# A change to a kernel

A Trainium2 kernel in raw Bass. Each change is traced through the code before it is run; then its result is given, and at the end why.

## The inputs

From the reference program:

~~~python
D_MODEL = 2048
BATCH = 1
SEQ = 256
DEPTH = 1
GRID_W = 64
N_META = 16
EPS = 1e-6
NEG_INF = -1e30
NA_HEADS = 8
NA_HEAD_DIM = 128
NA_WIN_ROWS = 8
NA_WIN_COLS = 16
NA_COL_BLOCK = 16
NA_KEY_COLS = NA_COL_BLOCK + NA_WIN_COLS
MLA_HEADS = 8
MLA_Q_RANK = 512
MLA_KV_RANK = 256
MLA_NOPE_DIM = 128
MLA_ROPE_DIM = 64
MLA_V_DIM = 128
MLA_QK_DIM = MLA_NOPE_DIM + MLA_ROPE_DIM
ROPE_THETA = 10000.0
Q_BLOCK = 128
D_FF = 5632
CONV_W = 3
NA_WIDTH = NA_HEADS * NA_HEAD_DIM
MLA_WIDTH = MLA_HEADS * MLA_V_DIM
D_MIX = NA_WIDTH + MLA_WIDTH
IN_COLS = 3 * NA_WIDTH + MLA_Q_RANK + MLA_KV_RANK + MLA_ROPE_DIM
IN_SPLITS = [NA_WIDTH, 2 * NA_WIDTH, 3 * NA_WIDTH, 3 * NA_WIDTH + MLA_Q_RANK, 3 * NA_WIDTH + MLA_Q_RANK + MLA_KV_RANK]
CONV_WIDTH = 3
CONV_GROUPS = 8
D_CONV = D_MODEL // 2
HGRN_HEADS = 8
HGRN_DK = 128
HGRN_DV = (D_MODEL // 2) // HGRN_HEADS
D_HGRN_K = HGRN_HEADS * HGRN_DK
D_HGRN_V = HGRN_HEADS * HGRN_DV
CHUNK = 64
N_MOD = 6
D_IN = sum(SPLITS)
def setup_inputs(seed=0):
    out = dict(first_inputs(seed))
    for name, value in second_inputs(seed + 1).items():
        if name != "x":
            out[name + "_2"] = value
    return out
def setup_inputs(seed=0):
    import zlib
    import numpy as np
    out = dict(_drawn_inputs(seed))
    spreads = {}
    factors = {'conv_b': 8.0,
     'b_ada_2': 3.462,
     'norm_mix_g_2': 8.0,
     'lb_param_2': 39.951,
     'gnorm_g_2': 200.0,
     'norm_ffn_g_2': 64.0,
     'norm_final_g_2': 21.337}
    for name, (base, spread) in spreads.items():
        noise = np.random.default_rng([zlib.crc32(name.encode()), seed]).standard_normal(out[name].shape)
        drawn = base * np.exp(spread * noise) if base else spread * noise
        out[name] = __import__('jax').numpy.asarray(drawn.astype(out[name].dtype))
    for name, factor in factors.items():
        out[name] = (out[name] * factor).astype(out[name].dtype)
    return out
~~~

## The kernel

This version passes the check below. Parts that the changes do not touch are left out, as marked.

~~~python
from contextlib import ExitStack
import numpy as np
import concourse.bass as bass
from concourse import mybir
F32 = mybir.dt.float32
F32R = mybir.dt.float32r
ALU = mybir.AluOpType
ACT = mybir.ActivationFunctionType
AX = mybir.AxisListType
P = 128
D = 2048
KD = D // P
META = 16
SEQ = 256
T = META + SEQ
HEADS = 8
# ... lines 17 to 22 left out
GRID = 64
SLAB = 2048
ROW_BYTES = 256
LEAD = 4
SLOT = 320
# ... lines 28 to 37 stand in the diff
VEC = {}
NVEC = 0
# ... lines 40 to 46 stand in the diff
NCONST = 0
for _name, _n in CONST_COLS:
    CST[_name] = NCONST
    NCONST += _n
def constants():
    out = np.zeros((P, NCONST), np.float32)
    def put(name, a):
# ... lines 54 to 68 stand in the diff
    ok = (kc[None, :] >= start[:, None]) & (kc[None, :] < start[:, None] + WIN)
    put("namask", np.where(ok, 0.0, NEG).astype(np.float32))
    put("eps", np.full((P, 8), EPS, np.float32))
    return out
def level_masks():
    s = np.arange(P)[:, None]
    t = np.arange(P)[None, :]
# ... lines 76 to 84 left out
NGC = 3
X0, XF, XS, XQ, XKV, XB, XHID, XOC, XOH = "x", "f", "s", "q", "kv", "b", "hid", "oc", "oh"
PAIR = [(0, 128), (128, 128)]
Q0 = META - 2
# ... lines 89 to 92 left out
        self.operand, self.t0, self.t1, self.tiles, self.banks = operand, t0, t1, tiles, banks
        self.slabs, self.use, self.done = [], [], 0
def make_plan():
# ... lines 96 to 98 left out
    def add(key, w, k0, nk, c0, ncols, operand, t0, t1, tiles=PAIR, banks=None):
        if banks is None:
            banks = ([0, 1], [2, 3])[parity[0]]
            parity[0] ^= 1
        banks = banks[:len(tiles)]
        g = Gemm(operand, t0, t1, tiles, banks)
        for b in banks:
            uses[b] += 1
            g.use.append(uses[b])
        step = min(SLAB // ncols, nk)
        for k in range(0, nk, step):
            n = min(step, nk - k)
            g.slabs.append(len(slabs))
            slabs.append((w, k0 + k, k, n, c0, ncols))
        g.done = len(slabs)
        gemms[key] = g
        order.append(key)
# ... lines 116 to 118 left out
    add(("kpe", 0), "w_in", 0, 16, 3840, 64, X0, 0, T, [(0, 64)])
    for o in ORDER:
# ... lines 121 to 127 stand in the diff
            add(("na", p, n), "w_in", 0, 16, 1024 * n + 256 * p, 256, X0, Q0 if n == 0 else 0, T)
    for n, k0, x in (("outb", 8, XB), ("outa", 0, X0)):
# ... lines 130 to 156 left out
SLABS, GEMMS, GEMM_ORDER = make_plan()
def ticks(nk):
    return {c for c in range(nk) if (c + 1) * 4 % nk == 0 or c == nk - 1}
class Lanes:
    def __init__(self):
        self.slow, self.quick, self.named, self.pumps = [], [], {}, {}
    def start(self, name, gen, slow=False, front=False):
        self.named[name] = gen
        self.pumps[gen] = 0
        queue = self.slow if slow else self.quick
        queue.insert(0 if front else len(queue), gen)
# ... lines 168 to 194 left out
    def drain(self, *names):
        while self.running(*names):
            self.pump()
# ... lines 198 to 201 left out
def pause(n):
    for _ in range(n):
        yield
def emit(gen):
# ... lines 206 to 213 stand in the diff
def event(names, name, n):
    return n * len(names) + names.index(name) + 1
# ... lines 216 to 246 left out
def build(nc, A, out):
    ctx = ExitStack()
    with ctx:
# ... lines 250 to 256 left out
        def sb(name, shape, dt=F32):
            t, cursor[0] = at(name, shape, dt, cursor[0])
            cursor[0] = (cursor[0] + 31) // 32 * 32
            return t
        def row_home(offset, place):
            return offset + (place - offset) % ROW_BYTES
        def sem(name):
            return ctx.enter_context(nc.semaphore(name))
# ... lines 265 to 277 left out
        H = sb("H", [P, KD, T])
        cst = sb("cst", [P, NCONST])
        vec = sb("vec", [P, NVEC])
# ... lines 281 to 293 left out
        ps = [ctx.enter_context(nc.psum_tensor(f"ps{i}", [P, 512], F32)) for i in range(8)]
        PX = ps[4:8]
# ... lines 296 to 309 stand in the diff
        mla_end = cursor[0]
        na_sets = [None, [[sb(f"na1{n}{j}", [P, T]) for n in "qkv"] for j in range(2)]]
# ... lines 312 to 315 left out
        lane_vt = [sb(f"vt{j}", [P, 3, P]) for j in range(4)]
        lane_p = [sb(f"lp{j}", [P, T]) for j in range(4)]
        arena_pt = sb("lpt", [P, 3, 2, T - Q0])
        lane_pt = [arena_pt[:, 0], arena_pt[:, 1], at("lpt2", [P, 2, T - Q0], F32, ada_off + 6 * T * 4)[0], arena_pt[:, 2]]
        lane_r = [sb(f"lr{j}", [P, T]) for j in range(4)]
# ... lines 321 to 373 left out
        def V(name, j=0, n=1):
            return vec[:, VEC[name] + j:VEC[name] + j + n]
# ... lines 376 to 382 stand in the diff
        lbm, lbe0, lbe1, lbs, lb, oml = (small[:, 80 + 8 * i:88 + 8 * i] for i in range(6))
        sc_m = float(192) ** -0.5
# ... lines 385 to 451 left out
        def last_use(key, j):
            g = GEMMS[key]
            return s_bank[g.banks[j]], g.use[j]
# ... lines 455 to 466 left out
        s_one, s_kp2, s_gq = sem("one_set"), sem("kpe_squared"), sem("gains_ready")
        s_krp, s_kr = sem("kpe_rotated"), sem("kpe_steps")
        s_lpe = [sem(f"lane_pe{i}") for i in range(4)]
        s_lact = [sem(f"lane_act{i}") for i in range(4)]
# ... lines 471 to 476 stand in the diff
        s_gain_in = sem("mix_gain_landed")
# ... lines 478 to 483 left out
        s_lpool = [sem(f"lane_squares_added{j}") for j in range(2)]
# ... lines 485 to 504 left out
        ROW = 7 * 31
# ... lines 506 to 514 left out
        def sync_program(sp):
# ... lines 516 to 518 left out
            def load_bias(p):
                rpb, mb = spread, A["na_meta_bias"]
                for j in range(2):
                    head = 2 * p + j
# ... lines 523 to 526 left out
                    for r in range(4):
                        src = bass.AP(tensor=rpb.tensor, offset=rpb.offset + head * GRID * ROW + (3 - r) * 31 + 15,
                                      ap=[[ROW - 1, GRID], [31, 4], [1, GRID]])
                        dst = na_bias[j][64 * (r % 2):64 * (r % 2) + 64, r // 2, META:T].rearrange("p (a b) -> p a b", a=4)
                        sp.dma_start(dst, src).then_inc(s_bias[j], 16)
                    for t in range(2):
                        src = bass.AP(tensor=mb.tensor, offset=mb.offset + head * META, ap=[[0, P], [1, META]])
                        sp.dma_start(na_bias[j][:, t, 0:META], src).then_inc(s_bias[j], 16)
            for q in range(4):
# ... lines 536 to 539 left out
                part = slice(back * n // 2, (back + 1) * n // 2)
# ... lines 541 to 562 left out
        def tensor_program(pe):
            lanes = Lanes()
            ada_done = [0]
            def gemm_raw(n, key, sums=None):
# ... lines 567 to 577 left out
                for i in g.slabs:
# ... lines 579 to 581 left out
                    for c in range(nk):
# ... lines 583 to 591 left out
                        for j, (o, w) in enumerate(g.tiles):
                            dst = ps[g.banks[j]][0:w, 0:t1 - t0]
# ... lines 594 to 602 left out
            def gemm(key, ready=None):
# ... lines 604 to 608 left out
                for i in g.slabs:
# ... lines 610 to 613 left out
                    for c in range(nk):
# ... lines 615 to 622 left out
                        for j, (o, w) in enumerate(g.tiles):
                            dst = ps[g.banks[j]][0:w, 0:n]
# ... lines 625 to 631 left out
            def gemm_by_head(key, ready=None):
                g = GEMMS[key]
                x = OPERAND[g.operand]
                (i,) = g.slabs
# ... lines 636 to 643 stand in the diff
                            pe.wait_ge(s_lo, 2 * i + 1)
                        if head == 0 and c == nk // 2:
# ... lines 646 to 652 stand in the diff
                            pe.matmul(dst, h[:, c, o:o + w], x[:, 1, c, g.t0:g.t1], start=False, stop=False)
                            m = pe.matmul(dst, l[:, c, o:o + w], x[:, 0, c, g.t0:g.t1], start=False, stop=(c == nk - 1))
                        if c == nk - 1:
                            m.then_inc((s_part, s_slab)[head], 1)
                        if head == 1 and c in ticks(nk):
# ... lines 658 to 672 left out
            def pair_sums(n):
# ... lines 674 to 678 left out
                for i in range(pairs):
                    pe.wait_ge(s_pd, PAIR_BASE[n] + i + 1)
                    pe.matmul(PX[2][:, 0:m], ones, bufs[i % len(bufs)][0][:, 0:m], start=(i == 0), stop=(i == pairs - 1)).then_inc(s_pp, 1)
            def square_sums(n):
# ... lines 683 to 691 left out
                pe.matmul(bank[:, 0:m], ones, bufs[(count - 3) % len(bufs)][:, 0:m], start=False, stop=False)
                pe.wait_ge(s_sq[who], SQ_ACT[n] + count)
                pe.matmul(bank[:, 0:m], ones, bufs[(count - 2) % len(bufs)][:, 0:m], start=False, stop=True).then_inc(s_ss, 1)
            def latent():
                yield from pause(2)
                pair_sums(N_CQ)
# ... lines 698 to 707 stand in the diff
                yield from pause(2)
                square_sums(n)
# ... lines 710 to 726 left out
            def rstds(lane):
                bank, k2, q2 = PX[lane], lane_r[lane], lane_p[lane]
# ... lines 729 to 731 left out
                m.then_inc(s_lpe[lane], 1)
            def attend(lane, ACT_EV, DVE_EV, n, v, qk, keys_of):
                bank, pb, ptb, pt2, vt = PX[lane], lane_p[lane], lane_pt[lane], lane_r[lane], lane_vt[lane]
                for j, (o, w) in enumerate(KT):
                    m = pe.transpose(bank[0:w, P * j:P * j + P], v[:, o:o + w], ident)
                m.then_inc(s_lpe[lane], 1)
                yield MORE
                yield from pause(PAUSES[0])
                def scores(j):
                    o, w = QT[j]
                    for i, (l, r) in enumerate(qk):
# ... lines 743 to 751 stand in the diff
                    for _ in range(5):
                        yield MORE
                    yield from pause(PAUSES[1] if j < 2 else PAUSES[2])
                    pe.wait_ge(s_ldve[lane], event(DVE_EV, f"nm{j}", n))
# ... lines 756 to 758 left out
                    m.then_inc(s_lpe[lane], 1)
                    yield MORE
                    yield from pause(PAUSES[3])
                    pe.wait_ge(s_lact[lane], event(ACT_EV, f"pt{j}", n))
                    if j < 2:
                        scores(j + 1)
                    else:
                        c = 0 if nk == T else META - Q0
                        pe.matmul(bank[:, 0:T - Q0], vt[:, 2, :], pt2[:, 0:T - Q0], start=True, stop=False)
                        pe.matmul(bank[:, c:T - Q0], vt[:, 0, :], ptb[:, 0, c:T - Q0], start=False, stop=False)
                        pe.matmul(bank[:, c:T - Q0], vt[:, 1, :], ptb[:, 1, c:T - Q0], start=False, stop=True).then_inc(s_lpe[lane], 1)
                    yield MORE
# ... lines 771 to 777 stand in the diff
                yield MORE
# ... lines 779 to 798 stand in the diff
                yield MORE
                yield MORE
                yield from pause(PAUSES[5])
                pe.wait_ge(s_lact[lane], event(NA_ACT, "sq", n))
                yield from attend(lane, NA_ACT, NA_DVE, n, v, [(q, k)], keys_na)
            gemm_raw(N_IN, ("cq", 0))
            gemm_raw(N_IN, ("cq", 1), first_sums)
# ... lines 806 to 816 stand in the diff
                    lanes.drain("mla0", "mla1")
                    lanes.start("mla1", mla(1, p), front=True)
# ... lines 819 to 824 left out
                if o[0] == "v":
                    lanes.drain("na0", "na1")
# ... lines 827 to 833 left out
            lanes.drain("mla0", "mla1")
# ... lines 835 to 965 left out
        def gpsimd_program(pool):
# ... lines 967 to 999 left out
            def latent():
# ... lines 1001 to 1004 left out
            def attend():
                yield MORE
                yield from pause(PAUSES[0])
                for j in range(3):
                    for _ in range(5):
                        yield MORE
                    yield from pause(PAUSES[1] if j < 2 else PAUSES[2])
                    yield MORE
                    yield from pause(PAUSES[3])
                    yield MORE
# ... lines 1015 to 1030 stand in the diff
                pool.wait_ge(s_bias[j], 96 * (p + 1))
                pool.tensor_tensor(na_bias[j][:, :, META:T], na_bias[j][:, :, META:T],
                                   C("namask", 256).unsqueeze(1).to_broadcast([P, 2, 256]), ALU.add).then_inc(s_nab[j], 1)
                yield from pause(PAUSES[4])
# ... lines 1035 to 1039 left out
            def ada():
# ... lines 1041 to 1046 left out
                for lane in range(4):
                    pool.wait_ge(s_lact[lane], event(NA_ACT, "out", 2) if lane < 2 else event(MLA_ACT, "out", 3))
# ... lines 1049 to 1069 left out
            for h in range(HEADS):
                src = bass.AP(tensor=A["na_rpb"].tensor, offset=A["na_rpb"].offset + h * 465 + 4 * 31, ap=[[0, GRID], [1, ROW]])
                pool.dma_start(spread[h].rearrange("(a b) -> a b", a=GRID), src).then_inc(s_spread, 16)
            lanes.start("norm", norm_lows(N_IN))
            for key in (("cq", 0), ("cq", 1), ("ckv", 0)):
# ... lines 1075 to 1080 stand in the diff
                if o[0] == "m":
                    lanes.drain("latent")
                    gemm(("qup", p))
                    lanes.reach(LAST_SCORES, "mla0", "mla1")
                    gemm(("kvup", p))
                    lanes.drain("mla0", "mla1")
# ... lines 1087 to 1090 left out
                if o[0] == "v":
                    lanes.drain("na0", "na1")
                    lanes.start("na1", na(1, p), front=True)
                    lanes.start("na0", na(0, p), front=True)
            lanes.drain("mla0", "mla1")
# ... lines 1096 to 1170 left out
        def scalar_program(act):
            lanes = Lanes()
            halves = [0]
            def split(upto):
                while halves[0] < min(upto, 2 * len(SLABS)):
                    i, h = divmod(halves[0], 2)
                    nk, ncols = SLABS[i][3], SLABS[i][5]
                    part = slice((0, nk // 2)[h] * ncols, (nk // 2, nk)[h] * ncols)
# ... lines 1179 to 1297 left out
            def latent():
# ... lines 1299 to 1318 left out
            def evac(key, j, w, dst, part=0):
                if part:
                    act.wait_ge(s_part, part)
                else:
                    act.wait_ge(s_slab, done(key))
                s, use = last_use(key, j)
                act.activation(dst, ps[GEMMS[key].banks[j]][0:w, 0:GEMMS[key].t1 - GEMMS[key].t0], ACT.Copy).then_inc(s, 1)
            def attend(lane, PE_EV, DVE_EV, n, dst, keys_of):
                bank, pb, ptb, pt2, vt, cc = PX[lane], lane_p[lane], lane_pt[lane], lane_r[lane], lane_vt[lane], lane_c[lane]
                rq = cc[:, 4:7]
                yield MORE
                act.wait_ge(s_lpe[lane], event(PE_EV, "vt", n))
                if n == 0:
                    act.wait_ge(s_vz, 4)
                act.activation(vt[:, 0:2, :], bank[:, 0:256].rearrange("p (a b) -> p a b", a=2), ACT.Copy)
                act.activation(vt[0:META, 2, :], bank[0:META, 256:384], ACT.Copy).then_inc(s_lact[lane], 1)
                yield from pause(PAUSES[0])
                for j, (o, w) in enumerate(QT):
                    nk = keys_of(j)
                    yield MORE
                    yield MORE
                    yield MORE
                    src, p_, sc = bank[0:w, 0:nk], pb[0:w, 0:nk], rq[0:w, j:j + 1]
                    if DVE_EV is NA_DVE:
                        src, sc = p_, 1.0
                    act.wait_ge(s_ldve[lane], event(DVE_EV, f"mx{j}", n))
                    act.activation(p_, src, ACT.Exp, bias=cc[0:w, 0:1], scale=sc, accum_out=cc[0:w, 1:2]).then_inc(s_lact[lane], 1)
                    yield MORE
                    yield MORE
                    yield from pause(PAUSES[1] if j < 2 else PAUSES[2])
                    yield MORE
                    act.wait_ge(s_lpe[lane], event(PE_EV, f"pt{j}", n))
                    if len(key_tiles(nk)) == 3:
                        act.activation(ptb[:, :, o - Q0:o - Q0 + w], bank[:, 0:256].rearrange("p (a b) -> p a b", a=2)[:, :, 0:w], ACT.Copy)
                    act.activation(pt2[0:META, o - Q0:o - Q0 + w], bank[0:META, 256:256 + w], ACT.Copy).then_inc(s_lact[lane], 1)
                    yield from pause(PAUSES[3])
                    yield MORE
                    if j == 2:
                        act.wait_ge(s_lpe[lane], event(PE_EV, "pv", n))
                        act.activation(dst, bank[:, 0:T - Q0], ACT.Copy).then_inc(s_lact[lane], 1)
                    yield MORE
            def rstds(lane, PE_EV, n, size):
                bank, r, rq = PX[lane], lane_r[lane], lane_c[lane][:, 4:7]
                yield MORE
                act.wait_ge(s_lpe[lane], event(PE_EV, "rs", n))
                act.activation(r[:, :], bank[:, 0:T], ACT.Sqrt, bias=eps, scale=1.0 / size).then_inc(s_lact[lane], 1)
                act.activation(rq, bank[:, 400:403], ACT.Sqrt, bias=eps, scale=1.0 / size).then_inc(s_lact[lane], 1)
# ... lines 1366 to 1388 stand in the diff
                act.activation(lane_r[lane][:, :], k[:, :], ACT.Square).then_inc(s_lact[lane], 1)
                yield from pause(PAUSES[4])
                yield from rstds(lane, NA_PE, n, 128)
                yield MORE
                yield from pause(PAUSES[5])
                yield from attend(lane, NA_PE, NA_DVE, n, out_a[:, head, Q0:T], keys_na)
                squares(N_A, head, out_a[:, head, Q0:T], s_lact[lane], event(NA_ACT, "out", n))
            act.dma_start(vec[:, 0:KD], A["vecs"][:, 0:KD]).then_inc(s_gain_in, 16)
            act.dma_start(vec[:, KD:NVEC], A["vecs"][:, KD:NVEC]).then_inc(s_vec, 16)
# ... lines 1398 to 1411 left out
            gemm(("cq", 0))
            gemm(("cq", 1))
# ... lines 1414 to 1436 stand in the diff
                        evac(("kvup", p), 2 * j + 1, P, mla_v[j][:, :], part)
                    gemm_by_head(("qup", p), query_out, ("mla0", "mla1"))
                    gemm_by_head(("kvup", p), key_value_out)
                    lanes.drain("mla0", "mla1")
# ... lines 1441 to 1449 left out
                if o[0] == "v":
                    lanes.drain("na0", "na1")
# ... lines 1452 to 1476 left out
            def ffn(b):
                gc_use = 2 * HALF * (b - 1)
                for f in range(2):
                    for g in range(HALF // 2):
                        gate, up = (b, "gate", f, g), (b, "up", f, g)
# ... lines 1482 to 1493 left out
                        for j in range(2):
                            u = first_use + j
                            gc, src = gct[u % NGC], ps[j]
# ... lines 1497 to 1501 left out
                            if b == 1:
                                if f == 0 and g < 2:
                                    src = ssq["ab"[j]]
# ... lines 1505 to 1653 left out
        def vector_program(dve):
# ... lines 1655 to 1678 left out
                def add(i):
                    x, x1 = bufs[i % len(bufs)]
                    dve.wait_ge(s_pa, PAIR_BASE[n] + i + 1)
                    dve.wait_ge(s_pm, PAIR_BASE[n] + i + 1)
                    dve.tensor_tensor(x[:, 0:m], x[:, 0:m], x1[:, 0:m], ALU.add).then_inc(s_pd, 1)
# ... lines 1684 to 1717 left out
            def query_out(g):
                dve.wait_ge(s_slab, done(("cq", g)))
                dve.wait_ge(s_rr, 1)
                for j in range(2):
                    s, _ = last_use(("cq", g), j)
                    dve.tensor_tensor(cq[:, 2 * g + j, Q0:T], ps[GEMMS[("cq", g)].banks[j]][:, 0:T - Q0], rstd[:, Q0:T], ALU.mult).then_inc(s, 1)
# ... lines 1724 to 1762 left out
            def latent():
# ... lines 1764 to 1786 left out
            def scaled_out(key, j, n, i):
# ... lines 1788 to 1790 left out
                    dve.wait_ge(s_ob, i - 1)
                dve.tensor_tensor(x, ps[GEMMS[key].banks[j]][:, 0:T - Q0], root_of(n)[:, 0:T - Q0], ALU.mult).then_inc(s, 1)
# ... lines 1793 to 1806 stand in the diff
                yield MORE
                yield from pause(PAUSES[0])
                for j, (o, w) in enumerate(QT):
                    nk = keys_of(j)
                    yield MORE
                    src, p_, sc = bank[0:w, 0:nk], pb[0:w, 0:nk], rq[0:w, j:j + 1]
                    dve.wait_ge(s_lpe[lane], event(PE_EV, f"s{j}", n))
                    if bias is not None:
                        dve.scalar_tensor_tensor(out=p_, in0=src, scalar=sc, in1=bias(j), op0=ALU.mult, op1=ALU.add).then_inc(s_ldve[lane], 1)
                        yield MORE
                        dve.wait_ge(s_ldve[lane], event(DVE_EV, f"mr{j}", n))
                        dve.tensor_reduce(cc[0:w, 0:1], p_, AX.X, ALU.max, negate=True).then_inc(s_ldve[lane], 1)
                    else:
                        dve.tensor_reduce(cc[0:w, 3:4], src, AX.X, ALU.max, negate=True).then_inc(s_ldve[lane], 1)
                        yield MORE
                        dve.wait_ge(s_ldve[lane], event(DVE_EV, f"mr{j}", n))
                        dve.tensor_tensor(cc[0:w, 0:1], cc[0:w, 3:4], sc, ALU.mult).then_inc(s_ldve[lane], 1)
                    yield MORE
                    yield MORE
                    dve.wait_ge(s_lact[lane], event(ACT_EV, f"ex{j}", n))
                    dve.reciprocal(cc[0:w, 2:3], cc[0:w, 1:2]).then_inc(s_ldve[lane], 1)
                    yield MORE
                    dve.wait_ge(s_ldve[lane], event(DVE_EV, f"rc{j}", n))
                    dve.tensor_scalar(p_, p_, cc[0:w, 2:3], None, ALU.mult).then_inc(s_ldve[lane], 1)
                    yield from pause(PAUSES[1] if j < 2 else PAUSES[2])
                    yield MORE
                    yield from pause(PAUSES[3])
                    yield MORE
                    yield MORE
            def rstds(lane, ACT_EV, n):
                r, rq = lane_r[lane], lane_c[lane][:, 4:7]
                yield MORE
                yield MORE
                dve.wait_ge(s_lact[lane], event(ACT_EV, "sk", n))
                dve.reciprocal(r[:, :], r[:, :]).then_inc(s_ldve[lane], 1)
                dve.wait_ge(s_lact[lane], event(ACT_EV, "sq", n))
                dve.reciprocal(rq, rq).then_inc(s_ldve[lane], 1)
# ... lines 1844 to 1865 stand in the diff
                q, k, v = sets_of(2 * p + j, j)
                bias = na_bias[j]
                def bias_of(t):
                    return bias[:, t, :] if t < 2 else bias[0:META - Q0, 0, 0:META]
                yield from pause(PAUSES[4])
                yield from rstds(lane, NA_ACT, n)
                dve.wait_ge(s_ldve[lane], event(NA_DVE, "rq", n))
                dve.scalar_tensor_tensor(out=k[:, :], in0=k[:, :], scalar=gq[:, 5:6], in1=lane_r[lane][:, :], op0=ALU.mult, op1=ALU.mult).then_inc(s_ldve[lane], 1)
# ... lines 1874 to 1902 left out
            def gain_of(k, name, groups):
                dst = one_sc[:, 16 * k:16 * k + 16]
# ... lines 1905 to 1909 left out
            def residual(key, j, c, t0, scale=None, old=None):
                s, use = last_use(key, j)
                new = ps[GEMMS[key].banks[j]][:, 0:T - t0]
                dst = H[:, c, t0:T]
                old = dst if old is None else old
                if scale is None:
                    dve.tensor_tensor(dst, new, old, ALU.add).then_inc(s, 1)
                else:
                    dve.scalar_tensor_tensor(out=dst, in0=new, scalar=scale, in1=old, op0=ALU.mult, op1=ALU.add).then_inc(s, 1)
# ... lines 1919 to 1926 left out
            query_out(1)
# ... lines 1928 to 1931 left out
            lanes.start("latent", latent())
# ... lines 1933 to 1942 stand in the diff
            for o in ORDER:
                p = int(o[1])
# ... lines 1945 to 1954 stand in the diff
                    lanes.reach(LAST_SCORES, "mla0", "mla1")
                    gemm(("kvup", p))
                    lanes.drain("mla0", "mla1")
# ... lines 1958 to 1963 left out
                if o[0] == "v":
                    lanes.drain("na0", "na1")
# ... lines 1966 to 1968 left out
            lanes.drain("mla0", "mla1")
# ... lines 1970 to 2013 left out
            def ffn(b):
                gc_use = 2 * HALF * (b - 1)
                for f in range(2):
                    for g in range(HALF // 2):
                        gate, up = (b, "gate", f, g), (b, "up", f, g)
# ... lines 2019 to 2035 left out
                        if b == 1:
                            for j in range(2):
                                u = first_use + j
                                n = HALF * f + 2 * g + j
                                gc, src = gct[u % NGC], ps[j]
                                s, _ = last_use(gate, j)
                                if f == 0 and g < 2:
                                    src, s = ssq["ab"[j]], s_ft
# ... lines 2044 to 2304 left out
_WEIGHTS = ["w_in", "w_q_up", "w_kv_up", "w_out", "w_gate", "w_up", "w_down", "w_ada_2", "w_in_2", "w_conv_out_2",
            "w_hgrn_out_2", "w_o_2", "w_ffn_gate_2", "w_ffn_up_2", "w_ffn_down_2", "na_rpb", "na_meta_bias"]
# ... lines 2307 to 2316 stand in the diff
            "vw0": inputs["conv_w_2"][0, 0], "vw1": inputs["conv_w_2"][0, 1], "vw2": inputs["conv_w_2"][0, 2],
            "lb0": inputs["lb_param_2"][0], "lb1": inputs["lb_param_2"][1], "gnorm_g": inputs["gnorm_g_2"][0],
            "ffn2_g": inputs["norm_ffn_g_2"][0], "fin_g": inputs["norm_final_g_2"], "c": inputs["c_2"][0]}
    flat = np.concatenate([np.asarray(rows[n]) for n, _ in VEC_ROWS])
    a["vecs"] = np.ascontiguousarray(flat.reshape(NVEC, P).T)
# ... lines 2322 to 2329 left out
def kernel(**inputs):
    import concourse.bacc as _bacc
    from concourse.bass_utils import run_bass_kernel_spmd as _run
    inputs = {k: np.asarray(v) for k, v in inputs.items()}
# ... lines 2334 to 2339 left out
~~~

## The check

Each version is built for the chip and then run in the instruction-level simulator with its race detector on. The run must end, and the outputs must be finite and agree with the reference within bounds. A version can fail by a data race, a semaphore race, a deadlock, NaN or inf, wrong values, a read of memory that it has not written, or a refusal by the build. The simulator fills memory that was never written with NaN and refuses most reads of bytes that still belong to an earlier tile.

## Change 1, to the kernel above

~~~diff
--- before.py
+++ after.py
@@ -28,10 +28,10 @@
 SLOTS = 27
 HID_PLANE = HALF * 256 + 64
 ORDER = "q0 m0 k0 v0 q1 m1 k1 v1 m2 q2 k2 v2 m3 q3 k3 v3".split()
-PAUSES = [1, 3, 2, 1, 2, 3, 2]
-LAST_SCORES = PAUSES[4] + PAUSES[5] + PAUSES[6] + PAUSES[0] + 2 * (PAUSES[1] + PAUSES[3]) + 1
+PAUSES = [1, 3, 2, 1, 2, 3]
+LAST_SCORES = PAUSES[4] + PAUSES[5] + PAUSES[0] + 2 * (PAUSES[1] + PAUSES[3]) + 1
 LEVELS = [1, 2, 4, 8, 16, 32, 64]
-VEC_ROWS = [("mix_g", 16), ("na_q_g", 1), ("na_k_g", 1), ("cq_g", 4), ("ckv_g", 2), ("mq_g", 2), ("mk_g", 2),
+VEC_ROWS = [("mix_g", 16), ("na_q_g", 1), ("na_k_g", 1), ("cq_g", 4), ("ckv_g", 2), ("mq_g", 2), ("mk_g", 2), ("mqt_g", 1), ("mkt_g", 1),
             ("na_out_g", 8), ("mla_out_g", 8), ("ffn_g", 16), ("cw0", 44), ("cw1", 44), ("cw2", 44), ("cb", 44),
             ("b_ada", 96), ("mix2_g", 16), ("vw0", 8), ("vw1", 8), ("vw2", 8), ("lb0", 8), ("lb1", 8),
             ("gnorm_g", 1), ("ffn2_g", 16), ("fin_g", 16), ("c", 16)]
@@ -40,7 +40,7 @@
 for _name, _n in VEC_ROWS:
     VEC[_name] = NVEC
     NVEC += _n
-CONST_COLS = [("ident", 128), ("ones", 128), ("eps", 8), ("rot", 64), ("cos", T), ("sin", T), ("namask", 256)]
+CONST_COLS = [("ident", 128), ("ones", 128), ("eps", 8), ("cos", T), ("sin", T), ("namask", 256)]
 FIRST_CONSTS = 264
 FIRST_ADDED = 11
 CST = {}
@@ -54,15 +54,10 @@
         out[:a.shape[0], CST[name]:CST[name] + a.shape[1]] = a
     put("ident", np.eye(P, dtype=np.float32))
     put("ones", np.ones((P, P), np.float32))
-    rot = np.zeros((64, 64), np.float32)
-    for i in range(32):
-        rot[32 + i, i] = -1.0
-        rot[i, 32 + i] = 1.0
-    put("rot", rot)
     inv = np.float32(10000.0) ** (-np.arange(0, 64, 2, dtype=np.float32) / np.float32(64))
     ang = np.arange(T, dtype=np.float32)[None, :] * inv[:, None]
-    put("cos", np.concatenate([np.cos(ang), np.cos(ang)], 0).astype(np.float32))
-    put("sin", np.concatenate([np.sin(ang), np.sin(ang)], 0).astype(np.float32))
+    put("cos", np.concatenate([np.cos(ang)] * 4, 0).astype(np.float32))
+    put("sin", np.concatenate([-np.sin(ang), np.sin(ang)] * 2, 0).astype(np.float32))
     qc = np.arange(P) % GRID
     start = np.clip(qc - WIN // 2, 0, GRID - WIN)
     kc = np.arange(SEQ) % GRID
@@ -121,7 +116,7 @@
         p = int(o[1])
         if o[0] == "m":
             banks = ([0, 1, 2, 3], [2, 3, 0, 1])[parity[0]]
-            add(("qup", p), "w_q_up", 0, 4, 384 * p, 384, XQ, Q0, T, [(0, 128), (128, 64), (192, 128), (320, 64)], banks)
+            add(("qup", p), "w_q_up", 0, 4, 384 * p, 384, XQ, Q0, T, [(128 * i, 128) for i in range(3)], banks)
             add(("kvup", p), "w_kv_up", 0, 2, 512 * p, 512, XKV, 0, T, [(128 * i, 128) for i in range(4)], banks)
         else:
             n = "qkv".index(o[0])
@@ -206,8 +201,8 @@
     for _ in gen:
         pass
 MLA_ACT = ["a1", "a2", "a3", "sk", "sq", "vt", "ex0", "pt0", "ex1", "pt1", "ex2", "pt2", "out"]
-MLA_DVE = ["n2", "rk", "rq", "n3", "n4", "ra", "rc", "rt", "mr0", "mx0", "rc0", "nm0", "mr1", "mx1", "rc1", "nm1", "mr2", "mx2", "rc2", "nm2"]
-MLA_PE = ["rs", "rope", "vt", "s0", "pt0", "s1", "pt1", "s2", "pt2", "pv"]
+MLA_DVE = ["rk", "rq", "n3", "n4", "mr0", "mx0", "rc0", "nm0", "mr1", "mx1", "rc1", "nm1", "mr2", "mx2", "rc2", "nm2"]
+MLA_PE = ["rs", "vt", "s0", "pt0", "s1", "pt1", "s2", "pt2", "pv"]
 NA_ACT = ["a1", "a3", "sk", "sq", "vt", "ex0", "pt0", "ex1", "pt1", "ex2", "pt2", "out"]
 NA_DVE = ["rk", "rq", "n3", "mr0", "mx0", "rc0", "nm0", "mr1", "mx1", "rc1", "nm1", "mr2", "mx2", "rc2", "nm2"]
 NA_PE = ["rs", "vt", "s0", "pt0", "s1", "pt1", "s2", "pt2", "pv"]
@@ -296,14 +291,15 @@
         first = [at(f"first{i}", [P, T], F32, arena + 4 * T * i)[0] for i in range(16)]
         cqx = sb("cqx", [P, 2, 4, T], F32R)
         ckvx = sb("ckvx", [P, 2, 2, T], F32R)
-        kpe = sb("kpe", [64, T])
+        kpe = sb("kpe", [P, T])
         kpe2 = sb("kpe2", [64, T])
         shared = cursor[0]
         cq = sb("cq", [P, 4, T])
         ckv = sb("ckv", [P, 2, T])
         cursor[0] = shared
         mla_q = [sb(f"mla_q{i}", [P, T]) for i in range(2)]
-        mla_qr = [sb(f"mla_qr{i}", [P, T]) for i in range(2)]
+        mla_qr = sb("mla_qr", [P, T])
+        mla_qt = sb("mla_qt", [P, T])
         mla_k = [sb(f"mla_k{i}", [P, T]) for i in range(2)]
         mla_kr = [sb(f"mla_kr{i}", [P, T]) for i in range(2)]
         mla_v = [sb(f"mla_v{i}", [P, T]) for i in range(2)]
@@ -376,7 +372,7 @@
         def C(name, n, rows=P):
             return cst[0:rows, CST[name]:CST[name] + n]
         ident, ones, eps = C("ident", P), C("ones", P), C("eps", 1)
-        cos, sin = C("cos", T, 64), C("sin", T, 64)
+        cos, sin = C("cos", T), C("sin", T)
         cact = small[:, 0:16]
         gq = small[:, 32:40]
         one_sc = small[:, 48:80]
@@ -471,6 +467,7 @@
         s_ldve = [sem(f"lane_dve{i}") for i in range(4)]
         s_pad = sem("rotary_padded")
         s_vz = sem("value_rows_zeroed")
+        s_qt, s_qrot = sem("rotary_query_turned"), sem("query_rotated")
         s_rh, s_rl, s_passed = (sem(f"raw_{n}") for n in ("hi", "lo", "chunk_multiplied"))
         s_shh, s_shl = sem("shift_hi"), sem("shift_lo")
         s_f2, s_fadd, s_fsum = sem("first_squared"), sem("first_squares_added"), sem("first_summed")
@@ -636,8 +633,8 @@
                 _, _, _, nk, _, ncols = SLABS[i]
                 h = wh[i % NS][:, 0:nk * ncols].rearrange("p (c n) -> p c n", c=nk)
                 l = wl[i % NS][:, 0:nk * ncols].rearrange("p (c n) -> p c n", c=nk)
-                for head in range(2):
-                    for j in (2 * head, 2 * head + 1):
+                for head, tiles in enumerate(([0, 1], [2, 3][:len(g.tiles) - 2])):
+                    for j in tiles:
                         pe.wait_ge(s_bank[g.banks[j]], g.use[j] - 1)
                     for c in range(nk):
                         if head == 0 and c == 0:
@@ -646,7 +643,7 @@
                             pe.wait_ge(s_lo, 2 * i + 2)
                         if head == 0 and ready is not None:
                             ready(c)
-                        for j in (2 * head, 2 * head + 1):
+                        for j in tiles:
                             o, w = g.tiles[j]
                             dst = ps[g.banks[j]][0:w, 0:g.t1 - g.t0]
                             pe.matmul(dst, h[:, c, o:o + w], x[:, 0, c, g.t0:g.t1], start=(c == 0), stop=False)
@@ -698,10 +695,6 @@
                 yield from pause(3)
                 pair_sums(N_CKV)
                 yield
-            def key_rope():
-                yield from pause(2)
-                pe.wait_ge(s_kr, 1)
-                pe.matmul(PX[1][0:64, 0:T], C("rot", 64, 64), kpe[:, :], start=True, stop=True).then_inc(s_krp, 1)
             def finish(n, *after):
                 while lanes.running(*after):
                     yield
@@ -743,9 +736,11 @@
                         m = pe.matmul(bank[0:w, 0:keys_of(j)], l[:, o:o + w], r[:, 0:keys_of(j)], start=(i == 0), stop=(i == len(qk) - 1))
                     m.then_inc(s_lpe[lane], 1)
                 pe.wait_ge(s_lact[lane], event(ACT_EV, "vt", n))
-                pe.wait_ge(s_ldve[lane], event(DVE_EV, "rt" if DVE_EV is MLA_DVE else "n3", n))
-                if DVE_EV is MLA_DVE and n == 0:
-                    pe.wait_ge(s_pad, 4)
+                pe.wait_ge(s_ldve[lane], event(DVE_EV, "n4" if DVE_EV is MLA_DVE else "n3", n))
+                if DVE_EV is MLA_DVE:
+                    pe.wait_ge(s_qrot, 3 * n + 3)
+                    if n == 0:
+                        pe.wait_ge(s_pad, 2)
                 scores(0)
                 for j, (o, w) in enumerate(QT):
                     nk = keys_of(j)
@@ -771,7 +766,7 @@
                     yield MORE
             def mla(j, p):
                 lane, n = 2 + j, p
-                q, qr, k, kr, v = mla_q[j], mla_qr[j], mla_k[j], mla_kr[j], mla_v[j]
+                q, k, kr, v = mla_q[j], mla_k[j], mla_kr[j], mla_v[j]
                 yield from pause(PAUSES[4])
                 pe.wait_ge(s_lpool[j], 2 * n + 2)
                 rstds(lane)
@@ -779,20 +774,14 @@
                 yield MORE
                 yield MORE
                 yield from pause(PAUSES[5])
-                pe.wait_ge(s_ldve[lane], event(MLA_DVE, "n2", n))
                 pe.wait_ge(s_lact[lane], event(MLA_ACT, "sq", n))
-                if n == 0:
-                    pe.wait_ge(s_pad, 4)
-                pe.matmul(PX[lane][0:64, 0:T - Q0], C("rot", 64), qr[:, Q0:T], start=True, stop=True).then_inc(s_lpe[lane], 1)
-                yield from pause(PAUSES[6])
-                pe.wait_ge(s_ldve[lane], event(MLA_DVE, "ra", n))
-                yield from attend(lane, MLA_ACT, MLA_DVE, n, v, [(q, k), (qr, kr)], lambda j: T)
+                yield from attend(lane, MLA_ACT, MLA_DVE, n, v, [(q, k), (mla_qr, kr)], lambda j: T)
             def na(j, p):
                 lane, n = j, p
                 q, k, v = sets_of(2 * p + j, j)
                 yield from pause(PAUSES[4])
                 if n == 0:
-                    pe.wait_ge(s_kr, 4)
+                    pe.wait_ge(s_kr, 3)
                 pe.wait_ge(s_lact[lane], event(NA_ACT, "a3", n))
                 rstds(lane)
                 yield MORE
@@ -806,11 +795,10 @@
             gemm_raw(N_IN, ("ckv", 0))
             lanes.start("latent", latent())
             gemm(("kpe", 0), normed(N_IN))
-            lanes.start("key_rope", key_rope())
             for o in ORDER:
                 p = int(o[1])
                 if o[0] == "m":
-                    lanes.drain("latent", "key_rope")
+                    lanes.drain("latent")
                     gemm_by_head(("qup", p), normed(N_CQ) if p == 0 else None)
                     lanes.reach(LAST_SCORES, "mla0", "mla1")
                     gemm_by_head(("kvup", p), normed(N_CKV) if p == 0 else None)
@@ -1015,16 +1003,17 @@
                     yield MORE
             def mla(j, p):
                 lane, n = 2 + j, p
-                q2, k2 = lane_p[lane][0:64, Q0:T], lane_r[lane][0:64, :]
+                rows = slice(64 * j, 64 * j + 64)
+                q2, k2 = lane_p[lane][rows, Q0:T], lane_r[lane][0:64, :]
                 pool.wait_ge(s_lact[lane], event(MLA_ACT, "a2", n))
-                pool.tensor_tensor(q2, q2, lane_pt[lane][0:64, :, :].rearrange("p a b -> p (a b)")[:, Q0:T], ALU.add).then_inc(s_lpool[j], 1)
+                pool.tensor_tensor(q2, q2, lane_pt[lane][rows, :, :].rearrange("p a b -> p (a b)")[:, Q0:T], ALU.add).then_inc(s_lpool[j], 1)
+                pool.wait_ge(s_lpool[j], 2 * n + 1)
                 pool.wait_ge(s_lact[lane], event(MLA_ACT, "a3", n))
                 pool.tensor_tensor(k2, k2, kpe2[:, :], ALU.add).then_inc(s_lpool[j], 1)
                 yield from pause(PAUSES[4])
                 for _ in range(3):
                     yield MORE
                 yield from pause(PAUSES[5])
-                yield from pause(PAUSES[6])
                 yield from attend()
                 squares(N_B, 2 * p + j)
             def na(j, p):
@@ -1075,6 +1064,12 @@
                 gemm(key)
             lanes.start("latent", latent())
             gemm(("kpe", 0))
+            pool.wait_ge(*last_use(("kpe", 0), 0))
+            pool.tensor_copy(kpe[64:P, :], kpe[0:64, :]).then_inc(s_krp, 1)
+            for i in range(4):
+                pool.wait_ge(s_krp, i + 1)
+                pool.tensor_copy(lane_r[1][32 * i:32 * i + 32, 0:T], kpe[32 * (i % 2 ^ 1):32 * (i % 2 ^ 1) + 32, :]).then_inc(s_krp, 1)
+            pool.wait_ge(s_krp, 5)
             pool.wait_ge(s_cst2, 16)
             for o in ORDER:
                 p = int(o[1])
@@ -1366,23 +1361,27 @@
                 yield MORE
             def mla(j, p):
                 lane, n, head = 2 + j, p, 2 * p + j
-                sqa, sqb = lane_p[lane], lane_pt[lane][0:64, :, :].rearrange("p a b -> p (a b)")[:, 0:T]
-                for dst, src, key, b in ((sqa[:, Q0:T], mla_q[j][:, Q0:T], "qup", 2 * j), (sqb[:, Q0:T], mla_qr[j][0:64, Q0:T], "qup", 2 * j + 1),
+                rows = slice(64 * j, 64 * j + 64)
+                sqa, sqb = lane_p[lane], lane_pt[lane][rows, :, :].rearrange("p a b -> p (a b)")[:, 0:T]
+                for dst, src, key, b in ((sqa[:, Q0:T], mla_q[j][:, Q0:T], "qup", j), (sqb[:, Q0:T], mla_qr[rows, Q0:T], "qup", 2),
                                          (lane_r[lane][:, :], mla_k[j][:, :], "kvup", 2 * j)):
                     act.wait_ge(*last_use((key, p), b))
                     act.activation(dst, src, ACT.Square).then_inc(s_lact[lane], 1)
+                if p and j == 0:
+                    act.wait_ge(s_qrot, 3 * p)
+                for o in (64 * j, 64 * j + 32):
+                    act.activation(mla_qt[o:o + 32, Q0:T], mla_qr[o ^ 32:(o ^ 32) + 32, Q0:T], ACT.Copy).then_inc(s_qt, 1)
                 yield from pause(PAUSES[4])
                 yield from rstds(lane, MLA_PE, n, 192)
                 yield MORE
                 yield from pause(PAUSES[5])
-                yield from pause(PAUSES[6])
                 yield from attend(lane, MLA_PE, MLA_DVE, n, out_b[:, head, Q0:T], lambda j: T)
                 squares(N_B, head, out_b[:, head, Q0:T], s_lact[lane], event(MLA_ACT, "out", n))
             def na(j, p):
                 lane, n, head = j, p, 2 * p + j
                 q, k, v = sets_of(head, j)
                 if n == 0:
-                    act.wait_ge(s_kr, 4)
+                    act.wait_ge(s_kr, 3)
                 act.wait_ge(*last_use(("na", p, 0), j))
                 act.activation(lane_p[lane][:, Q0:T], q[:, Q0:T], ACT.Square).then_inc(s_lact[lane], 1)
                 act.wait_ge(*last_use(("na", p, 1), j))
@@ -1414,23 +1413,26 @@
             gemm(("ckv", 0))
             lanes.start("latent", latent())
             gemm(("kpe", 0))
-            evac(("kpe", 0), 0, 64, kpe[:, :])
+            evac(("kpe", 0), 0, 64, kpe[0:64, :])
             act.wait_ge(*last_use(("kpe", 0), 0))
-            act.activation(kpe2[:, :], kpe[:, :], ACT.Square).then_inc(s_kp2, 1)
+            act.activation(kpe2[:, :], kpe[0:64, :], ACT.Square).then_inc(s_kp2, 1)
             act.wait_ge(s_vec, 16)
             act.activation(cact, V("c", 0, 16), ACT.Silu).then_inc(s_cact, 1)
             for o in ORDER:
                 p = int(o[1])
                 if o[0] == "m":
                     lanes.drain("latent")
-                    def query_out(j):
-                        if p == 0 and j == 0:
+                    def query_out(rotary):
+                        if rotary:
+                            evac(("qup", p), 2, P, mla_qr[:, Q0:T])
+                            return
+                        if p == 0:
                             act.wait_ge(s_nx, NORM_X[N_CKV + 1])
-                        if p:
-                            act.wait_ge(s_lpe[2 + j], event(MLA_PE, "s2", p - 1))
-                        part = 0 if j else 2 * p + 1
-                        evac(("qup", p), 2 * j, P, mla_q[j][:, Q0:T], part)
-                        evac(("qup", p), 2 * j + 1, 64, mla_qr[j][0:64, Q0:T], part)
+                        else:
+                            for j in range(2):
+                                act.wait_ge(s_lpe[2 + j], event(MLA_PE, "s2", p - 1))
+                        for j in range(2):
+                            evac(("qup", p), j, P, mla_q[j][:, Q0:T], 2 * p + 1)
                     def key_value_out(j):
                         part = 0 if j else 2 * p + 2
                         evac(("kvup", p), 2 * j, P, mla_k[j][:, :], part)
@@ -1793,14 +1795,14 @@
                 dve.wait_ge(*last_use(key, j))
                 return x
             def key_rope():
+                yield from pause(4)
                 dve.wait_ge(s_kp2, 1)
-                dve.tensor_scalar(kpe[:, :], kpe[:, :], vec[0:64, VEC["mk_g"] + 1:VEC["mk_g"] + 2], None, ALU.mult).then_inc(s_kr, 1)
-                yield from pause(2)
-                dve.wait_ge(s_krp, 1)
-                dve.tensor_tensor(lane_r[1][0:64, 0:T], PX[1][0:64, 0:T], sin, ALU.mult).then_inc(s_kr, 1)
-                dve.tensor_tensor(kpe[:, :], kpe[:, :], cos, ALU.mult).then_inc(s_kr, 1)
-                dve.wait_ge(s_kr, 3)
-                dve.tensor_tensor(kpe[:, :], kpe[:, :], lane_r[1][0:64, 0:T], ALU.add).then_inc(s_kr, 1)
+                dve.wait_ge(s_krp, 5)
+                turned = lane_r[1][:, 0:T]
+                dve.scalar_tensor_tensor(out=kpe[:, :], in0=kpe[:, :], scalar=V("mk_g", 1), in1=cos, op0=ALU.mult, op1=ALU.mult).then_inc(s_kr, 1)
+                dve.scalar_tensor_tensor(out=turned, in0=turned, scalar=V("mkt_g"), in1=sin, op0=ALU.mult, op1=ALU.mult).then_inc(s_kr, 1)
+                dve.wait_ge(s_kr, 2)
+                dve.tensor_tensor(kpe[:, :], kpe[:, :], turned, ALU.add).then_inc(s_kr, 1)
             def attend(lane, PE_EV, ACT_EV, DVE_EV, n, bias, keys_of):
                 bank, pb, cc = PX[lane], lane_p[lane], lane_c[lane]
                 rq = cc[:, 4:7]
@@ -1844,22 +1846,23 @@
                 yield MORE
             def mla(j, p):
                 lane, n = 2 + j, p
-                qr, k, kr, r, sqa = mla_qr[j], mla_k[j], mla_kr[j], lane_r[lane], lane_p[lane]
-                dve.wait_ge(s_lact[lane], event(MLA_ACT, "a2", n))
-                qr, kr = qr[0:64, Q0:T], kr[0:64, :]
-                dve.tensor_scalar(qr, qr, gq[0:64, 1:2], None, ALU.mult).then_inc(s_ldve[lane], 1)
+                rows = slice(64 * j, 64 * j + 64)
+                k, kr, r = mla_k[j], mla_kr[j], lane_r[lane]
                 yield from pause(PAUSES[4])
                 yield from rstds(lane, MLA_ACT, n)
                 dve.wait_ge(s_ldve[lane], event(MLA_DVE, "rq", n))
                 dve.scalar_tensor_tensor(out=k[:, :], in0=k[:, :], scalar=gq[:, 4:5], in1=r[:, :], op0=ALU.mult, op1=ALU.mult).then_inc(s_ldve[lane], 1)
-                dve.tensor_tensor(kr[:, :], kpe[:, :], r[0:64, :], ALU.mult).then_inc(s_ldve[lane], 1)
+                dve.tensor_tensor(kr[rows, :], kpe[rows, :], r[rows, :], ALU.mult).then_inc(s_ldve[lane], 1)
+                if j:
+                    qr, qt = mla_qr[:, Q0:T], mla_qt[:, Q0:T]
+                    dve.wait_ge(s_qt, 4 * n + 4)
+                    for i in (2, 3):
+                        dve.wait_ge(s_lact[i], event(MLA_ACT, "a2", n))
+                    dve.scalar_tensor_tensor(out=qr, in0=qr, scalar=gq[:, 1:2], in1=cos[:, Q0:T], op0=ALU.mult, op1=ALU.mult).then_inc(s_qrot, 1)
+                    dve.scalar_tensor_tensor(out=qt, in0=qt, scalar=gq[:, 3:4], in1=sin[:, Q0:T], op0=ALU.mult, op1=ALU.mult).then_inc(s_qrot, 1)
+                    dve.wait_ge(s_qrot, 3 * n + 2)
+                    dve.tensor_tensor(qr, qr, qt, ALU.add).then_inc(s_qrot, 1)
                 yield from pause(PAUSES[5])
-                dve.wait_ge(s_lpe[lane], event(MLA_PE, "rope", n))
-                dve.tensor_tensor(sqa[0:64, Q0:T], PX[lane][0:64, 0:T - Q0], sin[:, Q0:T], ALU.mult).then_inc(s_ldve[lane], 1)
-                dve.tensor_tensor(qr, qr, cos[:, Q0:T], ALU.mult).then_inc(s_ldve[lane], 1)
-                dve.wait_ge(s_ldve[lane], event(MLA_DVE, "rc", n))
-                dve.tensor_tensor(qr, qr, sqa[0:64, Q0:T], ALU.add).then_inc(s_ldve[lane], 1)
-                yield from pause(PAUSES[6])
                 yield from attend(lane, MLA_PE, MLA_ACT, MLA_DVE, n, None, lambda j: T)
             def na(j, p):
                 lane, n = j, p
@@ -1933,10 +1936,11 @@
             gemm(("kpe", 0))
             dve.tensor_scalar(gq[:, 0:2], V("mq_g", 0, 2), sc_m, None, ALU.mult).then_inc(s_gq, 1)
             dve.tensor_scalar(gq[:, 2:3], V("na_q_g"), sc_n, None, ALU.mult).then_inc(s_gq, 1)
-            dve.wait_ge(s_gq, 2)
+            dve.tensor_scalar(gq[:, 3:4], V("mqt_g"), sc_m, None, ALU.mult).then_inc(s_gq, 1)
+            dve.wait_ge(s_gq, 3)
             dve.tensor_tensor(gq[:, 4:5], gq[:, 0:1], V("mk_g"), ALU.mult).then_inc(s_gq, 1)
             dve.tensor_tensor(gq[:, 5:6], gq[:, 2:3], V("na_k_g"), ALU.mult).then_inc(s_gq, 1)
-            dve.wait_ge(s_gq, 4)
+            dve.wait_ge(s_gq, 5)
             dve.wait_ge(s_cst, 16)
             dve.wait_ge(s_cst2, 16)
             lanes.start("key_rope", key_rope())
@@ -1945,10 +1949,10 @@
                 if o[0] == "m":
                     lanes.drain("latent", "key_rope")
                     if p == 0:
-                        dve.wait_ge(s_kr, 4)
+                        dve.wait_ge(s_kr, 3)
                         dve.wait_ge(s_nx, NORM_X[N_CKV + 1])
-                        for x in mla_qr + mla_kr:
-                            dve.memset(x[64:P, :], 0.0).then_inc(s_pad, 1)
+                        for x in (mla_kr[0][64:P, :], mla_kr[1][0:64, :]):
+                            dve.memset(x, 0.0).then_inc(s_pad, 1)
                         for x in lane_vt:
                             dve.memset(x[:, 2, :], 0.0).then_inc(s_vz, 1)
                     gemm(("qup", p))
@@ -2307,10 +2311,15 @@
 def lay_out(inputs):
     a = {n: np.ascontiguousarray(inputs[n][0]) for n in _WEIGHTS}
     a["hT"] = np.ascontiguousarray(np.concatenate([inputs["meta_tokens"], inputs["x"][0]], 0).T)
-    pad = np.zeros(64, np.float32)
+    up = a["w_q_up"].reshape(512, HEADS // 2, 2, 192)
+    a["w_q_up"] = np.ascontiguousarray(np.concatenate(
+        [up[..., 0:P].reshape(512, HEADS // 2, 2 * P), up[..., P:192].reshape(512, HEADS // 2, P)], 2).reshape(512, 192 * HEADS))
+    rotary = {n: np.asarray(inputs[f"mla_{n}_g"][0])[P:192] for n in "qk"}
+    turned = {n: np.concatenate([x[32:64], x[0:32]]) for n, x in rotary.items()}
     rows = {"mix_g": inputs["mix_norm_g"][0], "na_q_g": inputs["na_q_g"][0], "na_k_g": inputs["na_k_g"][0],
             "cq_g": inputs["mla_cq_g"][0], "ckv_g": inputs["mla_ckv_g"][0],
-            "mq_g": np.concatenate([inputs["mla_q_g"][0], pad]), "mk_g": np.concatenate([inputs["mla_k_g"][0], pad]),
+            "mq_g": np.concatenate([inputs["mla_q_g"][0], rotary["q"]]), "mk_g": np.concatenate([inputs["mla_k_g"][0], rotary["k"]]),
+            "mqt_g": np.tile(turned["q"], 2), "mkt_g": np.tile(turned["k"], 2),
             "na_out_g": inputs["na_out_g"][0], "mla_out_g": inputs["mla_out_g"][0], "ffn_g": inputs["ffn_norm_g"][0],
             "cw0": inputs["conv_w"][0, 0], "cw1": inputs["conv_w"][0, 1], "cw2": inputs["conv_w"][0, 2],
             "cb": inputs["conv_b"][0], "b_ada": inputs["b_ada_2"][0], "mix2_g": inputs["norm_mix_g_2"][0],
~~~

### Trace

1. Hunks in order.
- `PAUSES` loses entry 6 and `LAST_SCORES` its term. `VEC_ROWS` gains `mqt_g` and `mkt_g`.
- `rot` leaves `CONST_COLS`; `cos` and `sin` go to 128 rows, with the sign folded into `sin`.
- `qup` has three 128-column tiles and three banks.
- `MLA_DVE` shrinks to 16 names, `MLA_PE` to 9.
- `kpe` becomes [P, T]; `mla_qr` is one tile; `mla_qt` is new. Semaphores `s_qt` and `s_qrot` are new.
- PE: `gemm_by_head` tile lists, no `key_rope`, no rope matmul, new waits in `attend`.
- Pool: rows 64j in the square sum, one extra wait, five copies counted by `s_krp`.
- ACT: squares, half-swaps into `mla_qt`, `kpe[0:64]`, new `query_out`.
- DVE: `key_rope`, `mla`, `gq` column 3, pads.
- Host: `w_q_up` reordered, gains duplicated and turned.

2. Event counts. DVE per head: `rstds` gives 2, k gives n3, kr gives n4, and three rounds of mr, mx, rc, nm give 12, so 16. PE: rs, vt, s0, pt0, s1, pt1, s2, pt2, pv are 9. `MLA_ACT` keeps 13: the half-swaps increment `s_qt`, not `s_lact`. Counts match.

3. `qup` banks. With parity 0 the banks are 0, 1, 2; otherwise 2, 3, 0. `add` slices `banks[:len(tiles)]`, so only three use counts rise. `[2, 3][:len(g.tiles) - 2]` gives [2] for `qup` and [2, 3] for `kvup`. Each head still makes one increment on `s_part` or `s_slab`: `qup` is 2p+1 and `kvup` 2p+2, as ACT waits. Evacuations are indices 0, 1, then 2, one increment each. Closed.

4. Weight layout. `up` is [512, 4, 2, 192]; each pair becomes 256 nope columns, then 128 rotary columns, which makes 384, and `384 * p` reads one pair. Rotary rows 0:64 are head 0 and 64:128 head 1. Total 1536 = 192 * 8. Closed.

5. Rotary values. Old `rot` gave out[i] = -x[32+i] and out[32+i] = x[i]. The new form is swap(x) * swap(g) * [-sin, sin]. ACT loops `o` over 0, 32, 64, 96 with source `o ^ 32` = 32, 0, 96, 64. The Pool source `32 * (i % 2 ^ 1)` is 32, 0, 32, 0 for destinations 0, 32, 64, 96. `turned` swaps the gain halves. `gq[:, 3:4]` carries `sc_m`, like `gq[:, 1:2]`. Algebra agrees, and every slice starts at a quadrant boundary.

6. Does the other head's rotary half leak into a score? `mla_qr` holds both heads, but `mla_kr[0][64:P]` and `mla_kr[1][0:64]` are zeroed, and DVE writes only `kr[rows]`. PE waits `s_pad` 2 at n = 0 and n4 each time. The other half multiplies zero by a finite value. Closed.

7. Norm sums. ACT squares rotary rows 64j into `lane_pt[lane][rows]` and Pool adds them into the same rows of `lane_p`. PE sums all 128 partitions with `ones`, so placement is immaterial. `kpe2` still holds 64 rows, squared before the gain. DVE waits `s_kp2` before changing `kpe`. Closed.

8. `mla_qr` and `mla_qt`, p = 0. Do they alias live data? `cq` takes 4*272*4 = 4352 bytes. Two `mla_q`, `mla_qr` and `mla_qt` take 4*1088 = 4352, so `mla_qt` has the place over `cq` that `mla_qr[1]` had. ACT waits `NORM_X[N_CKV + 1]` in `query_out(0)` before any of these writes. ACT then waits on bank index 2 before reading `mla_qr`, which covers its own write. `s_qt` reaches 4. DVE waits 4 and a2 on lanes 2 and 3, so every ACT read ends before the in-place multiply. Then `s_qrot` 2, the add, and 3; both PE lanes wait 3.

9. Middle and last trips. At p = 1 `query_out(0)` waits s2 of p = 0 on both lanes before any of `mla_q[0]`, `mla_q[1]`, `mla_qr` is overwritten; s2 follows `s_qrot` 3, so DVE reads are behind it too. `mla_qt`: j = 0 waits `s_qrot` 3, and j = 1 comes later on ACT if mla0 leads; PE prints mla1 started at the front, and the line that starts mla0 is left out. At p = 3: 9 for ACT, `s_qt` 16, `s_qrot` 11 then 12. Closed as far as printed.

10. Could ACT block on lane 3's s2 before issuing what lane 3 needs? The body of ACT's `gemm_by_head` is left out. `LAST_SCORES` = 2+3+1+2*(3+1)+1 = 15. ACT issues pt1 after 2+3+1+3+1+3 = 13 pauses, two before that mark. A lane one pump behind would still have issued pt1. No printed line forms a cycle.

11. Lane 2 waits on a rotation issued by lane 3's DVE generator. DVE mla1 issues it before `pause(PAUSES[5])`, which is 3, while mla0 first waits for s0 after that pause and `PAUSES[0]`. Lane 3's statistics need only the PE rs matmul and the ACT square roots, which precede PE `attend`. No cycle.

12. PE bank reuse in `mla`. Transposes into `PX[lane]` follow the wait for ACT sq, the last reader of the statistics. The dropped n2 and ra waits guarded only the rope matmul and its readout. `lane_r` is read by kr before n4, and ACT reuses it for pt2 only after later PE work. The `sqa` scratch write is gone. Closed.

13. Pool copies. The first waits for the `kpe` evacuation. Each later one waits `s_krp` i+1, so cores reading rows that other cores wrote or read are covered; the Trainium skill (GPSIMD Engine Reference) demands a semaphore for rows that a different core wrote. Is a copy from partitions 0:64 to 64:128 legal on Pool? The page says each core works on its own 16 partitions in ordinary compute, and the Trainium skill does not say whether input and output starts may differ. This stays a risk. Neither tile is in PSUM.

14. Who used `lane_r[1]` before Pool writes it? Formerly DVE wrote rows 0:64 after a PE matmul in `key_rope`; now Pool writes all rows once `kpe` is evacuated. `kpe` has one slab with ticks at c = 3, 7, 11, 15, so the N_CQ pair sums probably precede the final matmul, and the N_CKV pair may follow. The definition of `bufs` is left out, so overlap cannot be shown. Afterwards na lanes wait `s_kr` 3 on ACT and PE at n = 0. `kpe` rows 64:128 may overlay a `first` tile, but the same tile's rows 0:64 were already written by ACT, whose completion Pool awaits.

15. Can Pool's wait for the `kpe` evacuation stall it for ever? Its part, `norm_lows(N_IN)`, is issued by the end of `gemm(("kpe", 0))`, before the wait. ACT needs only PE's completion, with latent lanes pumped alike. DVE waits `s_krp` 5 only after four pauses. No cycle is visible.

16. DVE gains. `s_gq` counts 3 before columns 4 and 5 are formed, and 5 before use. `gq` column 3 has no printed earlier owner. Two-input instructions use equal start quadrants: `kr[rows]` reads `kpe[rows]` and `r[rows]`. `FIRST_CONSTS` 264 = 128+128+8 is unaffected by dropping `rot`.

17. Weighing. No printed line yields a certain fault. The riskiest new access is the shared `mla_qr` rewritten in place by DVE; it is closed by the waits on `s_qt` 4n+4 and a2 of both lanes, and on PE by `s_qrot` 3n+3. Remaining doubts are the earlier owner of `lane_r[1]` and Pool's partition-shifting copy. The forecast is a pass.

Verdict before the run: it passes the check (chance of passing: 78 in 100).

### Result

The version passed the check. It also gave the right result on a Trainium2 chip.

## Why change 1 passed

A near version failed with a data race:

~~~text
RaceCondition: Serialization hazard (Pool instruction with Q7 core 0 writing SBUF partitions 96-111 then Pool instruction with Q7 core 6 writing SBUF partitions 96-111): the earlier instruction is Pool instruction #38 and engine Pool is only synchronized with Pool instructions through #37 when the current instruction issues; two Q7 cores both reading, or both writing, the same 16 SBUF partitions at the same time can corrupt data and hang the Pool engine (seen on trn2 hardware). Make the Pool engine wait for the earlier instruction's completion before it issues the current one.
Earlier instruction:
[cut]
~~~

From that version to this one:

~~~diff
--- before.py
+++ after.py
@@ -1008,4 +1008,5 @@
                 pool.wait_ge(s_lact[lane], event(MLA_ACT, "a2", n))
                 pool.tensor_tensor(q2, q2, lane_pt[lane][rows, :, :].rearrange("p a b -> p (a b)")[:, Q0:T], ALU.add).then_inc(s_lpool[j], 1)
+                pool.wait_ge(s_lpool[j], 2 * n + 1)
                 pool.wait_ge(s_lact[lane], event(MLA_ACT, "a3", n))
                 pool.tensor_tensor(k2, k2, kpe2[:, :], ALU.add).then_inc(s_lpool[j], 1)
@@ -1069,4 +1070,5 @@
                 pool.wait_ge(s_krp, i + 1)
                 pool.tensor_copy(lane_r[1][32 * i:32 * i + 32, 0:T], kpe[32 * (i % 2 ^ 1):32 * (i % 2 ^ 1) + 32, :]).then_inc(s_krp, 1)
+            pool.wait_ge(s_krp, 5)
             pool.wait_ge(s_cst2, 16)
             for o in ORDER:
~~~

The change adds Pool copies that start at partitions other than 0. In Pool compute, Q7 cores are counted from the operand's start partition. The last copy writes `lane_r[1][32 * i:32 * i + 32, 0:T]` with i = 3, rows 96 to 127, so core 0 writes 96-111. A later 128-row Pool write starting at 0 gives the same 16 partitions to core 6.

The near version's message names exactly those cores and partitions. It says Pool #38 was unfinished while Pool was synchronized through #37. That fits the loop: `pool.wait_ge(s_krp, i + 1)` with i = 3 waits for 4, which covers the first four of five copies, and nothing covered the fifth. The other added wait covers an add that starts at partition 0 or 64, whose core 0 never touches 96-111, so #38 is that fifth copy. The later instruction's line is cut and cannot be named.

`pool.wait_ge(s_krp, 5)` after the loop makes Pool wait for all five copies before its next instruction. Different tiles do not help, because the clash is over partitions touched by two cores, not bytes. The other added line, `pool.wait_ge(s_lpool[j], 2 * n + 1)`, covers the query add, which for j = 1 starts at partition 64 and so has core 0 on 64-79, the partitions of core 4 in a 128-row instruction; the message shown does not report that pair.

The rule comes from the message. The Trainium skill (GPSIMD Engine Reference) supports its basis: consecutive Pool instructions are no barrier between cores. Inside the loop each copy waits for its predecessor. The full kernel passed the race detector and gave the right result on the chip.

The trace in hindsight. The forecast was right. Step 13 came nearest: it saw that "Each later one waits `s_krp` i+1" and justified this by rows other cores wrote or read. It did not ask what follows the fifth copy, whose count of 5 Pool waits for only after the loop, nor did it consider two cores merely sharing 16 partitions. Step 17 named the shared `mla_qr` as riskiest; that closure stands but is not where the near version broke.

The result settles step 13's doubt: the Pool copies between different start partitions build and give right values. Step 14's doubt about the earlier owner of `lane_r[1]` is settled for this version by the race-free pass. Steps 9, 10, 14 and 15 leaned partly on left-out lines or pump order.

To carry over. When a change adds Pool compute instructions whose operands start at a partition other than 0, count the Q7 cores from that start and check that a wait or an explicit drain on Pool covers the last of them before its next instruction in which another core likewise reads, or likewise writes, the same 16 partitions, even in an unrelated tile.
